# A change to a kernel

A Trainium2 kernel in Tile. Each change is traced through the code before it is run; then its result is given, and at the end why.

## The inputs

From the reference program:

~~~python
D_MODEL = 1024
BATCH = 1
SEQ = 1024
DEPTH = 2
DEC_BATCH = 1
DEC_SEQ = 32
PAST_LEN = 1024
CHUNK = 64
N_MIXERS = 2
N_SSM_LAYERS = (DEPTH + 1) // 2
N_ATTN_LAYERS = DEPTH // 2
SSM_GROUP = 16
SSM_GROUPS = D_MODEL // SSM_GROUP
SSM_STATE = 64
DT_MIN = 1e-3
DT_MAX = 1e-1
N_HEADS = 16
N_KV_HEADS = 4
HEAD_DIM = 64
ATTN_WIDTH = N_HEADS * HEAD_DIM
KV_WIDTH = N_KV_HEADS * HEAD_DIM
IDX_HEADS = 8
IDX_DIM = 64
TOPK_MAX = 256
Q_BLOCK = 128
ROT_DIM = HEAD_DIM // 4
ROPE_THETA = 500000.0
OFF_K = ATTN_WIDTH
OFF_V = OFF_K + KV_WIDTH
OFF_QI = OFF_V + KV_WIDTH
OFF_KI = OFF_QI + IDX_HEADS * IDX_DIM
OFF_WI = OFF_KI + IDX_DIM
IN_COLS = OFF_WI + IDX_HEADS
D_FF = 2816
CONV_W = 3
EPS = 1e-6
NEG = -1e30
kernel_name = "hybrid_s5_dsa_convffn_stream_step"
~~~

The reference program's inputs, by name, type and shape:

~~~text
x_prompt: float32 [1, 1024, 1024]
x_sample: float32 [1, 32, 1024]
state_ssm_re: float32 [1, 1, 64, 64]
state_ssm_im: float32 [1, 1, 64, 64]
cache_k: float32 [1, 1, 1024, 4, 64]
cache_v: float32 [1, 1, 1024, 4, 64]
cache_kidx: float32 [1, 1, 1024, 64]
cache_conv: float32 [2, 1, 2, 2816]
norm_mix: float32 [2, 1024]
norm_ffn: float32 [2, 1024]
ssm_lambda_re: float32 [1, 64, 64]
ssm_lambda_im: float32 [1, 64, 64]
ssm_log_dt: float32 [1, 64]
ssm_b_re: float32 [1, 64, 64, 16]
ssm_b_im: float32 [1, 64, 64, 16]
ssm_c_re: float32 [1, 64, 16, 64]
ssm_c_im: float32 [1, 64, 16, 64]
ssm_d: float32 [1, 1024]
ssm_w_glu: float32 [1, 1024, 2048]
ssm_b_glu: float32 [1, 2048]
attn_w_in: float32 [1, 1024, 2120]
attn_q_norm: float32 [1, 64]
attn_k_norm: float32 [1, 64]
attn_w_o: float32 [1, 1024, 1024]
ffn_w_up: float32 [2, 1024, 5632]
ffn_conv_w: float32 [2, 3, 2816]
ffn_conv_b: float32 [2, 2816]
ffn_w_down: float32 [2, 2816, 1024]
~~~

## The kernel

This version passes the check below. Parts that the changes do not touch are left out, as marked.

~~~python
import math
from contextlib import ExitStack, contextmanager
import numpy as np
import concourse.bass as bass
import concourse.tile as tile
from concourse import mybir
F32 = mybir.dt.float32
F32R = mybir.dt.float32r
I32 = mybir.dt.int32
AF = mybir.ActivationFunctionType
ALU = mybir.AluOpType
AX = mybir.AxisListType
PS = bass.MemoryType.PSUM
P = 128
D = 1024
KD = D // P
T = 1056
TP = 1024
TS = 32
BLK = 352
# ... lines 21 to 23 left out
EPS = 1e-6
MAGIC = 0x5F3759DF
MAGF = 12582912.0
class Trunk:
    def __init__(self, tc, ctx, I, O):
        self.tc, self.nc, self.I, self.O = tc, tc.nc, I, O
        nc = self.nc
        self.const = ctx.enter_context(tc.tile_pool(name="const", bufs=1))
        self.xp = ctx.enter_context(tc.tile_pool(name="xp", bufs=1))
        self.ident = self.const.tile([P, P], F32, name="ident")
# ... lines 34 to 38 left out
            self.load_vectors(c.enter_context(tc.tile_pool(name="vr", bufs=2)))
        self.xh, self.xl = [], []
    def open_dense(self, ctx):
        self.main = ctx.enter_context(self.tc.tile_pool(name="main", bufs=1))
        self.xt = self.main.tile([P, KD, T], F32, name="xt")
    def open_weights(self, ctx):
        self.open_psum(ctx)
        self.wr = ctx.enter_context(self.tc.tile_pool(name="wr", bufs=3, side="right"))
        self.wp = ctx.enter_context(self.tc.tile_pool(name="wp", bufs=4, side="right"))
# ... lines 48 to 54 stand in the diff
        nc, I = self.nc, self.I
        srcs = [
            ("norm_mix", I["norm_mix"].rearrange("l (k p) -> (l k) p", p=P)),
# ... lines 58 to 67 left out
        rows = [pool.tile([P, P], F32, tag="vrow", name="vrow", bufs=3) for _ in range(nt)]
        at = 0
        for name, s in srcs:
            self.voff[name] = at
            n, o = s.shape[0], 0
            while o < n:
                t, r = divmod(at, P)
                c = min(n - o, P - r)
                nc.scalar.dma_start(rows[t][r : r + c, :], s[o : o + c, :])
                o += c
                at += c
        for t in range(nt):
            n = min(P, total - t * P)
            ps = self.ps("aux")
            nc.tensor.transpose(ps[:, :n], rows[t][:n, :], self.ident[:n, :n])
            nc.vector.tensor_copy(self.vec[:, t * P : t * P + n], ps[:, :n])
# ... lines 84 to 98 stand in the diff
        nc.vector.tensor_sub(lo, raw, hi.bitcast(F32))
        return hi, lo
    def product(self, ps, terms):
        nc = self.nc
        n = len(terms)
        for i, (wh, wl, xh, xl) in enumerate(terms):
# ... lines 105 to 107 left out
    def rsqrt(self, y, m, tmp, iters=3):
        nc = self.nc
        yi = y.bitcast(I32)
        nc.vector.tensor_single_scalar(yi, m.bitcast(I32), 1, op=ALU.logical_shift_right)
        nc.vector.tensor_scalar(yi, yi, -1.0, float(MAGIC), op0=ALU.mult, op1=ALU.add)
        for _ in range(iters):
            nc.vector.tensor_mul(tmp, y, y)
            nc.vector.scalar_tensor_tensor(tmp, tmp, -0.5, m, op0=ALU.mult, op1=ALU.mult)
            nc.vector.scalar_tensor_tensor(y, tmp, 1.5, y, op0=ALU.add, op1=ALU.mult)
    def norm_block(self, b, gname, g0):
# ... lines 118 to 120 left out
        for k in range(KD):
            if k == 0:
                nc.scalar.activation(acc, self.xt[:, k, sl], AF.Square)
            else:
                sq = self.sm.tile([P, BLK], F32, tag="nsq", name="nsq")
                nc.scalar.activation(sq, self.xt[:, k, sl], AF.Square)
                nc.vector.tensor_add(acc, acc, sq)
        ps = self.ps("aux")
# ... lines 129 to 131 left out
        ms = self.sm.tile([P, 3], F32, tag="nms", name="nms")
        rs = self.sm.tile([P, 3], F32, tag="nrs", name="nrs")
        tm = self.sm.tile([P, 3], F32, tag="ntm", name="ntm")
# ... lines 135 to 139 left out
        pb = self.ps("aux")
# ... lines 141 to 151 left out
        nc, I = self.nc, self.I
# ... lines 153 to 163 left out
        nc, O = self.nc, self.O
# ... lines 165 to 176 left out
        sh = list(x.shape)
        k = pool.tile(sh, F32, tag="ek", name="ek")
        r = pool.tile(sh, F32, tag="er", name="er")
        q = pool.tile(sh, F32, tag="eq", name="eq")
# ... lines 181 to 192 left out
        nc.vector.scalar_tensor_tensor(dst, q, 1.0, ki.bitcast(F32), op0=ALU.add, op1=ALU.mult)
    def cmul(self, pool, orr, oi, xr, xi, yr, yi):
        nc = self.nc
        sh = list(xr.shape)
# ... lines 197 to 205 left out
    def ssm_loads(self, tmp):
        nc, I = self.nc, self.I
        G, N = 64, 64
# ... lines 209 to 230 left out
        for r, nm in enumerate(("re", "im", "re")):
            nc.sync.dma_start(bb[:, r], I["ssm_b_" + nm][0])
            nc.scalar.dma_start(cc[:, :, r], I["ssm_c_" + nm][0])
        return dict(lam=lam, ldt=ldt, hin=hin, dsk=dsk, gn=gn, bb=bb, cc=cc, x=x, xs=xs)
    def ssm_params(self, pool, tmp, ld):
        nc, I = self.nc, self.I
        G, N = 64, 64
# ... lines 238 to 259 left out
        t1 = tmp.tile(small, F32, name="t1")
# ... lines 261 to 274 left out
        pr = tmp.tile([G, 9, N], F32, name="pr")
# ... lines 276 to 331 left out
        st = tmp.tile(small, F32, name="st")
# ... lines 333 to 341 left out
        nc.vector.scalar_tensor_tensor(st, raf, kb, st, op0=ALU.mult, op1=ALU.add)
# ... lines 343 to 358 left out
        for dst, src, r0, perm, scale in (
            (bst, bb, 0, True, None), (bsw, bb, 1, True, None), (ca, cc, 0, False, sgn), (cb, cc, 1, False, None)):
# ... lines 361 to 376 left out
        ps = self.ps()
# ... lines 378 to 380 left out
        return dict(smt=smt, wo=wo, bst=bst, bsw=bsw, ca=ca, cb=cb, dg=dg)
# ... lines 382 to 386 left out
        nc, I = self.nc, self.I
        x, xs = ld["x"], ld["xs"]
        ss = tmp.tile([P, KD, 8], F32, name="ss")
        ms = tmp.tile([P, 9], F32, name="msx")
        rs = tmp.tile([P, 9], F32, name="rsx")
        tm = tmp.tile([P, 9], F32, name="tmx")
        nc.vector.memset(ms[:, 8:9], 1.0)
        for o in range(KD):
            junk = tmp.tile([P, 8, P], F32, tag="junk", name="junk", bufs=2)
# ... lines 396 to 398 left out
        junk = tmp.tile([P, 8, P], F32, tag="junk", name="junk", bufs=2)
# ... lines 400 to 420 left out
    def ssm(self):
        nc, I, O = self.nc, self.I, self.O
        C = 133
        with ExitStack() as ctx:
            self.open_psum(ctx)
            pool = ctx.enter_context(self.tc.tile_pool(name="ssm", bufs=1))
            with self.tc.tile_pool(name="ssmt", bufs=1) as tmp:
# ... lines 428 to 470 left out
                cp = wk.tile([P, 8, 9, 16], F32, tag="cp", name="cp", bufs=2)
# ... lines 472 to 486 left out
                kr = wk.tile([16, 8, P], F32, tag="kr", name="kr", bufs=1)
                for h in range(2):
                    ps = self.ps("aux")
# ... lines 490 to 501 left out
                    ps = self.ps("aux")
# ... lines 503 to 526 left out
                cos = wk.tile([P, 3, C], F32, tag="cos", name="cos", bufs=2)[:, :ng]
                sin = wk.tile([P, 3, C], F32, tag="sin", name="sin", bufs=2)[:, :ng]
# ... lines 529 to 548 left out
                nc.vector.tensor_mul(ga, v3(p1), w["cos"])
                nc.vector.tensor_mul(gb, v3(p2), w["sin"])
# ... lines 551 to 558 left out
                nc.vector.tensor_mul(pc[:, :, 1:], en, w["cos"])
                nc.vector.tensor_mul(pq[:, :, 1:], en, w["sin"])
# ... lines 561 to 564 left out
            def outputs(d, w):
                o, g0, ng, ut = w["o"], w["g0"], w["ng"], w["ut"]
                if g0 == 0:
                    yo[o] = wk.tile([P, 8, C], F32, tag="yo", name="yo", bufs=2)
                py = self.ps()
                for g in range(ng):
                    oy = py[:, g * C : (g + 1) * C]
                    nc.tensor.matmul(oy, d["tz"][:, g0 + g], ut[:, g], start=True, stop=False)
                    nc.tensor.matmul(oy, d["cp"][:, g0 + g, 1:9, :].rearrange("p d q -> p (d q)"), w["pc"][:, g, 0:C], start=False, stop=False)
                    nc.tensor.matmul(oy, d["cps"][:, g0 + g].rearrange("p d q -> p (d q)"), w["pq"][:, g, 0:C], start=False, stop=True)
                nc.scalar.copy(yo[o][:, g0 : g0 + ng], w["v3"](py))
            def rows(o):
                zo = wk.tile([P, 8, C], F32, tag="zo", name="zo", bufs=1)
                for i in range(8):
                    nc.sync.dma_start(zo[:, i, :], yo[o][16 * i : 16 * i + 16])
                nc.scalar.activation(zo, zo, AF.Gelu_apprx_tanh)
                self.xh.append(self.xp.tile([P, T], F32R, tag="xh", name="xh", bufs=KD))
                self.xl.append(self.xp.tile([P, T], F32R, tag="xl", name="xl", bufs=KD))
                for t0, t1, c0, c1 in ((0, TP, 0, 128), (TP, T, 129, 133)):
                    src = zo[:, :, c0:c1]
                    hi = self.xh[o][:, t0:t1].rearrange("p (c i) -> p i c", i=8)
                    lo = self.xl[o][:, t0:t1].rearrange("p (c i) -> p i c", i=8)
                    nc.scalar.copy(hi, src)
                    nc.vector.tensor_sub(lo, src, hi.bitcast(F32))
            subs = [(o, s) for o in range(KD) for s in range(3)]
            ops = {0: taps(0)}
# ... lines 591 to 608 left out
            ps = self.ps("aux")
            nc.tensor.matmul(ps[:, :P], pcf.rearrange("p f g -> p (f g)"), self.ident, start=True, stop=False)
            nc.tensor.matmul(ps[:, :P], psf.rearrange("p f g -> p (f g)"), swap, start=False, stop=True)
            fin = wk.tile([P, P], F32, name="fin")
            nc.vector.tensor_copy(fin, ps[:, :P])
            for f, nm in enumerate(("prompt", "sample")):
                nc.sync.dma_start(O["ssm_re_" + nm][0, 0], fin[64 * f : 64 * f + 64, 0:64])
                nc.sync.dma_start(O["ssm_im_" + nm][0, 0], fin[64 * f : 64 * f + 64, 64:128])
    def glu(self, after_block):
        nc, I = self.nc, self.I
# ... lines 619 to 626 stand in the diff
                    for ps, (hi, lo) in ((pa, wa), (pg, wg)):
                        self.product(ps[:, :BLK], [(hi[:, k], lo[:, k], self.xh[k][:, sl], self.xl[k][:, sl]) for k in range(KD)])
                    sg = gp.tile([P, BLK], F32, tag="sg", name="sg")
                    nc.scalar.activation(sg, pg[:, :BLK], AF.Sigmoid, bias=self.col("b_glu", KD + m))
                    nc.vector.scalar_tensor_tensor(sg, pa[:, :BLK], self.col("b_glu", m), sg, op0=ALU.add, op1=ALU.mult)
                    nc.vector.tensor_add(self.xt[:, m, sl], self.xt[:, m, sl], sg)
                    if m == KD - 1:
                        after_block(b)
    def project(self, ps, t, w, kw, a, b):
        o, n = self.toks[t]
        for k in range(KD):
            hi, lo = w[k // kw]
            c = k % kw
            xh, xl = self.xh[k][:, o : o + n], self.xl[k][:, o : o + n]
            self.nc.tensor.matmul(ps, xh, hi[:, c, a:b], start=(k == 0), stop=False)
            self.nc.tensor.matmul(ps, xh, lo[:, c, a:b], start=False, stop=False)
            self.nc.tensor.matmul(ps, xl, hi[:, c, a:b], start=False, stop=(k == KD - 1))
    def rotary(self, eng, pool, x, cos, sin, tag):
        cut = lambda v, a, b: v[(slice(None),) * (len(x.shape) - 1) + (slice(a, b),)]
        r = pool.tile(list(x.shape[:-1]) + [16], F32, tag=tag, name=tag, bufs=1)
        eng.tensor_mul(cut(r, 0, 8), cut(x, 8, 16), cut(sin, 0, 8))
        eng.tensor_mul(cut(r, 8, 16), cut(x, 0, 8), cut(sin, 8, 16))
        eng.tensor_mul(cut(x, 0, 16), cut(x, 0, 16), cos)
        eng.tensor_add(cut(x, 0, 16), cut(x, 0, 16), r)
# ... lines 651 to 654 left out
    def stack(self, dst, ps):
        nc = self.nc
        nc.scalar.copy(dst, ps)
        nc.vector.tensor_sub(dst[64:128], ps[64:128], dst[64:128].bitcast(F32))
    def attn_inputs(self, ctx):
        nc, I = self.nc, self.I
        tc = self.tc
# ... lines 662 to 674 stand in the diff
        self.rss = mp.tile([P, 4], F32, name="rss")
        sc = {i: mp.tile([P, ext[i]], F32, name=f"score{i}") for i in range(2, NT)}
        mask = {i: sc[i].bitcast(BF)[:, : ext[i]] for i in sc}
        m1 = mp.tile([P, 256], BF, name="mask1")
        nc.gpsimd.memset(m1, 0.0)
        nc.gpsimd.memset(m1[0:64, 192:256], -BIG)
        mask[1], mask[0] = m1, m1[:, 128:256]
        self.mask = mask
        with ExitStack() as pctx:
            cp = pctx.enter_context(tc.tile_pool(name="ac", bufs=1, side="left"))
            cos = cp.tile([P, NT, 16], F32, name="cos")
            sin = cp.tile([P, NT, 16], F32, name="sin")
            nc.scalar.dma_start(cos, I["c_cos"])
            nc.scalar.dma_start(sin, I["c_sin"])
            tabs = {}
            for nm, src in (("q", "attn_q_norm"), ("k", "attn_k_norm")):
                g = cp.tile([P, 64], F32, name=nm + "gain")
                nc.scalar.dma_start(g, I[src][0:1].to_broadcast([P, 64]))
                c = cp.tile([P, NT, 16], F32, name=nm + "cos")
                s = cp.tile([P, NT, 16], F32, name=nm + "sin")
                row = lambda a, b: g[:, a:b].rearrange("p (t c) -> p t c", t=1).to_broadcast([P, NT, b - a])
                nc.gpsimd.tensor_mul(c, cos, row(0, 16))
# ... lines 697 to 708 stand in the diff
        nc, I, O = self.nc, self.I, self.O
        NT = len(self.toks)
        ext = self.ext
        wi = ip.tile([P, NT, 8], F32, name="wi")
        kh = ip.tile([P, T], F32R, tag="kh", name="kh")
        kl = ip.tile([P, T], F32R, tag="kl", name="kl")
        ksh = ip.tile([P, TS], F32R, name="ksh")
        ksl = ip.tile([P, TS], F32R, name="ksl")
        qs = ip.tile([P, 8, TS], F32R, name="qs")
        tab = lambda v, t, n, h: v[:n, t : t + 1].to_broadcast([n, h, 16])
        def keys(t, ps):
            o, n = self.toks[t]
            ki = ip.tile([P, 2, 64], F32, tag="ki", name="ki", bufs=2)
            nc.scalar.copy(ki[:n], ps[:n, 0:64].rearrange("p (d c) -> p d c", d=1).to_broadcast([n, 2, 64]))
            nc.scalar.mul(wi[:n, t], ps[:n, 64:72], 8.0**-0.5)
            self.rotary(nc.vector, ip, ki[:n], tab(cos, t, n, 2), tab(sin, t, n, 2), "rki")
            nc.sync.dma_start((O["kidx_prompt"][0, 0, o : o + n] if t < 8 else O["kidx_sample"][0, 0]), ki[:n, 0])
            pt = self.ps("aux")
            nc.tensor.transpose(pt[:, :n], ki[:n].rearrange("p d c -> p (d c)"), self.ident[:n, :n])
            if t < 8:
                self.split_rows(kh[:, o : o + n], kl[:, o : o + n], pt[:, :n])
            else:
                self.split_rows(ksh, ksl, pt[:, :n])
        def queries(t, ps, h0):
            n = self.toks[t][1]
            qi = ip.tile([P, 4, 2, 64], F32, tag="qi", name="qi", bufs=2)
            nc.scalar.copy(qi[:n], ps[:n, :256].rearrange("p (h d c) -> p h d c", d=1, c=64).to_broadcast([n, 4, 2, 64]))
            self.rotary(nc.vector, ip, qi[:n].rearrange("p h d c -> p (h d) c"), tab(cos, t, n, 8), tab(sin, t, n, 8), "rqi")
            pt = self.ps("aux")
# ... lines 738 to 760 left out
        wk = [(0, 3), (3, 6), (6, 8)]
        wa = [self.weight(W[:, a:b, OQI + 256 : OKI + 72]) for a, b in wk]
# ... lines 763 to 787 left out
        ch = ip.tile([P, T], F32R, tag="kh", name="ch")
        cl = ip.tile([P, T], F32R, tag="kl", name="cl")
        for h in range(2):
            kr = ip.tile([P, 4, 2, 64], F32, tag="qi", name="kr", bufs=2)
            src = I["cache_kidx"][0, 0, 512 * h : 512 * h + 512].rearrange("(t p) c -> p t c", p=P)
            for d in range(2):
                nc.sync.dma_start(kr[:, :, d], src)
            pt = self.ps("aux")
            for j in range(4):
                nc.tensor.transpose(pt[:, j * P : (j + 1) * P], kr[:, j].rearrange("p d c -> p (d c)"), self.ident)
            self.split_rows(ch[:, 512 * h : 512 * h + 512], cl[:, 512 * h : 512 * h + 512], pt)
# ... lines 799 to 908 stand in the diff
                ps = self.ps()
# ... lines 910 to 936 stand in the diff
        def keys(g, sample):
# ... lines 938 to 948 stand in the diff
                if sample:
                    nc.sync.dma_start(kr[:TS, 8, d], kd[TP:T, hs])
            nc.sync.dma_start(vr[:, 0:8], tiles(cv[:, g] if sample else vd[0:TP, hs]))
            if sample:
                nc.sync.dma_start(vr[:TS, 8], vd[TP:T, hs])
            for t0 in range(0, nt, 4):
                ps = self.ps("t")
                t1 = min(t0 + 4, nt)
                e = min(n, t1 * P) - t0 * P
                for t in range(t0, t1):
                    m = min(P, n - t * P)
                    nc.tensor.transpose(ps[:, (t - t0) * P : (t - t0) * P + m], kr[:m, t].rearrange("p d c -> p (d c)"), self.ident[:m, :m])
                self.split_rows(kh[:, t0 * P : t0 * P + e], kl[:, t0 * P : t0 * P + e], ps[:, :e])
            for t0, t1, m in ((0, 8, P), (8, nt, TS)):
# ... lines 963 to 980 stand in the diff
            mx = ap.tile([P, 2, 4], F32, tag="mx", name="mx", bufs=3)
            n = len(qs)
            prs = []
            for j, q in enumerate(qs):
                pr = ap.tile([P, T], F32, tag="p", name="p", bufs=6)
                prs.append(pr)
                for c, (c0, c1) in enumerate(cuts):
# ... lines 988 to 998 left out
        def finish(pe, pd, n, cols, rsrc):
            t = ap.tile([P, 2, P], F32, tag="ot", name="ot", bufs=2)[:, :, :n]
            u = ap.tile([P, 2, P], F32, tag="ou", name="ou", bufs=2)[:, :, :n]
            nc.scalar.copy(t[0:64], pe[64:128])
            nc.scalar.copy(t[64:128], pd[0:64])
            nc.vector.tensor_add(u[0:64], pe[0:64], t[0:64])
            nc.vector.tensor_add(u[64:128], pd[64:128], t[64:128])
            nc.vector.tensor_mul(u, u, rsrc)
            k0, o = cols
# ... lines 1008 to 1014 stand in the diff
            for t0 in range(0, nk, per):
                ts = range(t0, min(t0 + per, nk))
                ps = self.ps("t")
                rows = min(P, x - t0 * P)
                for t in ts:
                    m = min(P, x - t * P)
                    for j, pr in enumerate(prs):
# ... lines 1022 to 1027 left out
                for t in ts:
                    m = min(P, x - t * P)
                    c = (t - t0) * w
                    nc.tensor.matmul(oc, vv[:m, t], ph[:m, c : c + w], start=(t == 0), stop=False)
                    nc.tensor.matmul(oc, vv[:m, t], pl[:m, c : c + w], start=False, stop=(t == nk - 1))
        def spread(sums):
            nc.vector.reciprocal(sums, sums)
# ... lines 1035 to 1041 stand in the diff
        live = {}
        def scores(g, i, par):
# ... lines 1044 to 1051 stand in the diff
                sums = ap.tile([P, 4], F32, tag="sums", name="sums", bufs=3)
                live[g, i] = dict(sums=sums)
            d = live[g, i]
            if i < 8:
                qs = [q[:, (2 * j + par) * P : (2 * j + par + 1) * P] for j in range(2)]
                o = 4 * i + par
                d[par] = softmax(qs, kh, kl, ext[i], mask[i], self.rsq[:, g, o : o + 3 : 2], d["sums"][:, par : 4 : 2])
                if par == 1:
                    d["L"] = spread(d["sums"])
            else:
                d[par] = softmax([q[:, 0:P]], kh, kl, T, mask[8], self.rss[:, g : g + 1], d["sums"][:, 0:1])
                nc.vector.reciprocal(d["sums"][:, 0:1], d["sums"][:, 0:1])
                L = ap.tile([P, 4, 64], F32, tag="L", name="L", bufs=2)[:, 0]
                nc.gpsimd.tensor_copy(L, d["sums"][:, 0:1].to_broadcast([P, 64]))
                d["L"] = L
        def outputs(g, i, par):
            d = live[g, i]
            vv = ops[g, i == 8][2]
            if par == 0:
                d["po"] = self.ps("o")
            po = d["po"]
# ... lines 1073 to 1086 stand in the diff
                for r in range(2):
# ... lines 1088 to 1102 stand in the diff
        for m in range(KD):
            hi, lo = self.weight(wo[:, :, m * P : (m + 1) * P])
            for b in range(NB):
                sl = slice(b * BLK, (b + 1) * BLK)
                ps = self.ps()
                self.product(ps[:, :BLK], [(hi[:, k], lo[:, k], self.xh[k][:, sl], self.xl[k][:, sl]) for k in range(KD)])
# ... lines 1109 to 1111 left out
    def ffn(self, layer, after_block=None):
        nc, I = self.nc, self.I
# ... lines 1114 to 1117 left out
        with ExitStack() as ctx:
# ... lines 1119 to 1121 left out
            def up(f):
# ... lines 1123 to 1181 left out
            ps = self.ps("aux")
# ... lines 1183 to 1187 left out
def trunk(tc, I, O):
    with ExitStack() as ctx:
# ... lines 1190 to 1192 left out
        with ExitStack() as attn:
            with ExitStack() as c:
                k.open_weights(c)
                with ExitStack() as n:
                    k.open_norm(n)
                    with tc.tile_pool(name="ld", bufs=1) as pool:
                        k.load_x(pool)
                    k.glu(lambda b: k.norm_block(b, "norm_ffn", 0))
                    k.ffn(0, lambda b: k.norm_block(b, "norm_mix", KD))
# ... lines 1202 to 1208 stand in the diff
            k.out_proj(lambda b: k.norm_block(b, "norm_ffn", KD))
            k.ffn(1)
            with tc.tile_pool(name="st", bufs=1) as pool:
                k.store_y(pool)
def host_constants():
    f = np.float32
    ident = np.eye(P, dtype=f)
# ... lines 1216 to 1241 left out
def kernel(**inputs):
# ... lines 1243 to 1247 left out
    arrays, I, O = {}, {}, {}
    for name, a in given.items():
        arrays[f"in_{name}_dram"] = a
        I[name] = nc.dram_tensor(f"in_{name}_dram", a.shape, mybir.dt.from_np(a.dtype), kind="ExternalInput").ap()
    for name, shape in _OUTS:
        O[name] = nc.dram_tensor(f"out_{name}_dram", shape, F32, kind="ExternalOutput").ap()
# ... lines 1254 to 1257 left out
~~~

## The check

Each version is built for the chip and then run in the instruction-level simulator with its race detector on. The run must end, and the outputs must be finite and agree with the reference within bounds. A version can fail by a data race, a semaphore race, a deadlock, NaN or inf, wrong values, a read of memory that it has not written, or a refusal by the build. The simulator fills memory that was never written with NaN and refuses most reads of bytes that still belong to an earlier tile. Tile gives a tile its slot at its first write; tiles of one tag take their slots in the order in which the code first writes them, while other ready work may be reordered; a deadlock over slots is found when the kernel is built.

## Change 1, to the kernel above

~~~diff
--- before.py
+++ after.py
@@ -48,7 +48,7 @@
     def open_norm(self, ctx):
         self.sm = ctx.enter_context(self.tc.tile_pool(name="sm", bufs=2))
     def ps(self, tag="mm"):
-        return self.psp.tile([P, 512], F32, tag=tag, name="ps_" + tag, bufs={"mm": 6, "aux": 2, "s": 3, "t": 2, "o": 2, "x": 1}[tag])
+        return self.psp.tile([P, 512], F32, tag=tag, name="ps_" + tag, bufs={"mm": 6, "aux": 2, "s": 3, "t": 4, "o": 1}[tag])
     def open_psum(self, ctx):
         self.psp = ctx.enter_context(self.tc.tile_pool(name="psp", bufs=1, space=PS))
     def load_vectors(self, pool):
@@ -84,15 +84,24 @@
     def col(self, name, i):
         o = self.voff[name] + i
         return self.vec[:, o : o + 1]
-    def weight(self, view, sh=None):
-        nc = self.nc
-        sh = sh or list(view.shape)
+    def weight(self, view, pool=False):
+        nc = self.nc
+        sh = list(view.shape)
         raw = self.wr.tile(sh, F32, tag="wraw", name="wraw")
-        if len(view.shape) == len(sh):
-            nc.sync.dma_start(raw, view)
+        nc.sync.dma_start(raw, view)
+        hi = self.wp.tile(sh, F32R, tag="whi", name="whi")
+        lo = self.wp.tile(sh, F32R, tag="wlo", name="wlo")
+        if pool:
+            self.pool_split(hi, lo, raw)
         else:
-            for k in range(sh[1]):
-                nc.sync.dma_start(raw[:, k], view[:, :, k])
+            nc.scalar.copy(hi, raw)
+            nc.vector.tensor_sub(lo, raw, hi.bitcast(F32))
+        return hi, lo
+    def weight_rows(self, view, sh):
+        nc = self.nc
+        raw = self.wr.tile(sh, F32, tag="wraw", name="wraw")
+        for k in range(sh[1]):
+            nc.sync.dma_start(raw[:, k], view[:, :, k])
         hi = self.wp.tile(sh, F32R, tag="whi", name="whi")
         lo = self.wp.tile(sh, F32R, tag="wlo", name="wlo")
         nc.scalar.copy(hi, raw)
@@ -619,8 +628,8 @@
         w = I["ssm_w_glu"][0].rearrange("(k g q) f -> q g k f", g=8, q=16)
         with self.tc.tile_pool(name="glu", bufs=2) as gp:
             for m in range(KD):
-                wa = self.weight(w[:, :, :, m * P : (m + 1) * P], [P, KD, P])
-                wg = self.weight(w[:, :, :, D + m * P : D + (m + 1) * P], [P, KD, P])
+                wa = self.weight_rows(w[:, :, :, m * P : (m + 1) * P], [P, KD, P])
+                wg = self.weight_rows(w[:, :, :, D + m * P : D + (m + 1) * P], [P, KD, P])
                 for b in range(NB):
                     sl = slice(b * BLK, (b + 1) * BLK)
                     pa, pg = self.ps(), self.ps()
@@ -662,13 +671,13 @@
         self.toks = self.token_tiles()
         NT = len(self.toks)
         self.ext = ext = [P * (i + 1) for i in range(8)] + [T]
-        BIG = float(2.0**100)
+        BIG = self.BIG = float(2.0**100)
         BF = mybir.dt.bfloat16
         W = I["attn_w_in"][0].rearrange("(k p) f -> p k f", p=P)
         OK, OV, OQI, OKI = 1024, 1280, 1536, 2048
         mp = ctx.enter_context(tc.tile_pool(name="mask", bufs=1))
         dp = ctx.enter_context(tc.tile_pool(name="spill", bufs=1, space=bass.MemoryType.DRAM))
-        self.qd = dp.tile([T, 1024], F32, name="qd")
+        self.qd = dp.tile([T, 4, 512], F32, name="qd")
         self.kd = dp.tile([T, 256], F32, name="kd")
         self.vd = dp.tile([T, 256], F32, name="vd")
         self.rsq = mp.tile([P, 4, NT * 4], F32, name="rsq")
@@ -697,12 +706,11 @@
                 nc.gpsimd.tensor_mul(s[:, :, 0:8], sin[:, :, 0:8], row(8, 16))
                 nc.gpsimd.tensor_mul(s[:, :, 8:16], sin[:, :, 8:16], row(0, 8))
                 tabs[nm] = (g, c, s)
+            self.project_kv(cp, W[:, :, OK:OQI], tabs["k"])
             self.index_scores(cp, W, OQI, OKI, cos, sin, sc)
-            self.select(cp, sc, mask, BIG)
-            self.project_heads(cp, W, OK, tabs["k"], self.kd, 0, None)
-            self.project_heads(cp, W, OV, None, self.vd, 0, None)
+            self.select(mp, cp, sc)
             for g in range(4):
-                self.project_heads(cp, W, 256 * g, tabs["q"], self.qd, 256 * g, g)
+                self.project_q(cp, W[:, :, 256 * g : 256 * g + 256], tabs["q"], g)
             for h in range(4):
                 nc.sync.dma_start(self.rss[TS * h : TS * h + TS], self.rsq[0:TS, :, 32 + h])
     def index_scores(self, ip, W, OQI, OKI, cos, sin, sc):
@@ -799,110 +807,142 @@
         logits(qs, TS, 8, 8, 0, [(c, c + 512, ch[:, c : c + 512], cl[:, c : c + 512]) for c in (0, 512)] + [(TP, T, ksh, ksl)], True)
         for t in range(2, 8):
             nc.gpsimd.memset(sc[t][0:64, ext[t] - 64 : ext[t]], -1e30)
-    def select(self, wk, sc, mask, BIG):
+    def select(self, mp, wk, sc):
         nc = self.nc
         ext = self.ext
         BF = mybir.dt.bfloat16
         K = 256.0
-        sets = {"v": [2, 3, 4, 6], "a": [5, 7, 8]}
-        rows = lambda t: self.toks[t][1]
-        junk = lambda nm, t: wk.tile([P, T], BF, tag="r", name=nm, bufs=3)[: rows(t), : ext[t]]
-        st = {}
-        for e, ts in sets.items():
-            n = len(ts)
-            f = lambda nm, dt=F32: wk.tile([P, n], dt, tag=f"{nm}_{e}", name=f"{nm}_{e}", bufs=1)
-            d = dict(cnt=f("cnt"), key=f("key", I32), m=f("m", I32), cand=f("cand", I32), up=f("up", I32), n=n, ts=ts)
-            nc.vector.memset(d["cnt"], 0.0)
-            if e == "a":
-                d["thr"] = f("thr")
-                for i, t in enumerate(ts):
-                    nc.vector.memset(d["thr"][:, i : i + 1], 2 * K - ext[t])
-                d["mn"] = f("mn", I32)
-                d["df"] = f("df")
-            st[e] = d
-        def count(e, d, first):
-            for i, t in enumerate(d["ts"]):
-                n = rows(t)
-                c = d["cnt"][:n, i : i + 1]
-                if e == "v":
-                    thr = 0.0 if first else d["cand"].bitcast(F32)[:n, i : i + 1]
-                    nc.vector.tensor_scalar(junk("jv", t), sc[t][:n], thr, 0.0, op0=ALU.is_ge, op1=ALU.add, accum_out=c)
+        TOP = -(2**31)
+        ts = [2, 3, 4, 6, 7, 5, 8]
+        n = len(ts)
+        high, low = 5, 4
+        f = lambda nm, dt=F32: mp.tile([P, n], dt, name=nm)
+        cnt, key, m, cand, up, val, need = f("cnt"), f("key", I32), f("m", I32), f("cand", I32), f("up", I32), f("val", I32), f("need")
+        nc.vector.memset(cnt, 0.0)
+        thr, sg = {}, {}
+        for c in (high, low):
+            thr[c], sg[c] = f(f"thr{c}"), f(f"sg{c}", I32)
+            nc.vector.memset(thr[c][:, 0:c], K)
+            for i in range(c, n):
+                nc.vector.memset(thr[c][:, i : i + 1], 2 * K - ext[ts[i]])
+        half = {}
+        kh = wk.tile([P, T], F32, tag="kh", name="half").bitcast(BF)
+        q0, q1 = (wk.tile([P, 512], F32, tag="q", name="half", bufs=2).bitcast(BF) for _ in range(2))
+        for t, v in ((2, q0[:, 0:384]), (3, q1[:, 0:512]), (4, q0[:, 384:1024]), (6, kh[:, 0:896]), (7, kh[:, 896:1920])):
+            half[t] = v
+            nc.vector.tensor_copy(v, sc[t].bitcast(BF)[:, 1 : 2 * ext[t] : 2])
+        junk = [wk.tile([P, T], BF, tag="r", name="junk", bufs=3) for _ in range(2)]
+        def count(c, first):
+            for i, t in enumerate(ts):
+                r = self.toks[t][1]
+                x = sc[t][:r] if i >= c or c == low else half[t]
+                o = cnt[:r, i : i + 1]
+                j = junk[i >= c][:r, : ext[t]]
+                y = cand.bitcast(F32)[:r, i : i + 1]
+                if i < c:
+                    nc.vector.tensor_scalar(j, x, 0.0 if first else y, 0.0, op0=ALU.is_ge, op1=ALU.add, accum_out=o)
                 else:
-                    bias = 0.0 if first else d["cand"].bitcast(F32)[:n, i : i + 1]
-                    nc.scalar.activation(junk("ja", t), sc[t][:n], AF.Sign, bias=bias, accum_out=c)
-        def passed(e, d, mul):
-            if e == "v":
-                nc.vector.tensor_scalar(d["up"], d["cnt"], K, mul, op0=ALU.is_ge, op1=ALU.mult)
-            else:
-                nc.vector.tensor_sub(d["df"], d["cnt"], d["thr"])
-                nc.vector.tensor_scalar(d["up"], d["df"], 0.0, mul, op0=ALU.is_ge, op1=ALU.mult)
-        TOP = -(2**31)
-        for e, d in st.items():
-            count(e, d, True)
-            passed(e, d, 1.0)
-            nc.vector.tensor_single_scalar(d["key"], d["up"], 31, op=ALU.logical_shift_left)
-            nc.vector.tensor_scalar_sub(d["m"], d["up"], 1.0)
-            nc.vector.tensor_single_scalar(d["m"], d["m"], TOP, op=ALU.bitwise_or)
-            if e == "a":
-                nc.vector.tensor_single_scalar(d["mn"], d["m"], TOP, op=ALU.bitwise_xor)
+                    nc.scalar.activation(j, x, AF.Sign, bias=0.0 if first else y, accum_out=o)
+        count(high, True)
+        nc.vector.tensor_tensor(up, cnt, thr[high], op=ALU.is_ge)
+        nc.vector.tensor_single_scalar(key, up, 31, op=ALU.logical_shift_left)
+        nc.vector.tensor_scalar_sub(m, up, 1.0)
+        nc.vector.tensor_single_scalar(m, m, TOP, op=ALU.bitwise_or)
+        for c in (high, low):
+            nc.vector.tensor_copy(sg[c][:, 0:c], m[:, 0:c])
+            nc.vector.tensor_single_scalar(sg[c][:, c:n], m[:, c:n], TOP, op=ALU.bitwise_xor)
         for bit in range(30, -1, -1):
-            for e, d in st.items():
-                nc.vector.scalar_tensor_tensor(
-                    d["cand"], d["key"], 1 << bit, d["m" if e == "v" else "mn"], op0=ALU.bitwise_or, op1=ALU.bitwise_xor)
-                count(e, d, False)
-                passed(e, d, float(1 << bit))
-                nc.vector.tensor_tensor(d["key"], d["key"], d["up"], op=ALU.bitwise_or)
-        for e, d in st.items():
-            val = wk.tile([P, d["n"]], I32, tag=f"val_{e}", name="val", bufs=1)
-            need = wk.tile([P, d["n"]], F32, tag=f"need_{e}", name="need", bufs=1)
-            nc.vector.memset(need, 0.0)
-            def above():
-                for i, t in enumerate(d["ts"]):
-                    n = rows(t)
-                    nc.vector.tensor_scalar(
-                        junk("ab", t), sc[t][:n], val.bitcast(F32)[:n, i : i + 1], 0.0, op0=ALU.is_gt, op1=ALU.add, accum_out=need[:n, i : i + 1])
-            nc.vector.tensor_tensor(val, d["key"], d["m"], op=ALU.bitwise_xor)
+            c = high if bit >= 16 else low
+            nc.vector.scalar_tensor_tensor(cand, key, 1 << bit, sg[c], op0=ALU.bitwise_or, op1=ALU.bitwise_xor)
+            count(c, False)
+            nc.vector.tensor_tensor(up, cnt, thr[c], op=ALU.is_ge)
+            nc.vector.scalar_tensor_tensor(key, up, bit, key, op0=ALU.logical_shift_left, op1=ALU.bitwise_or)
+        nc.vector.tensor_tensor(val, key, m, op=ALU.bitwise_xor)
+        self.found = {}
+        for i, t in enumerate(ts):
+            r = self.toks[t][1]
+            cols = lambda v: v[:r, i : i + 1]
+            self.found[t] = dict(sc=sc[t][:r], val=cols(val), need=cols(need), key=cols(key), m=cols(m), up=cols(up), half=i >= low)
+    def make_mask(self, t, tile):
+        nc = self.nc
+        if t not in self.found:
+            return
+        BF = mybir.dt.bfloat16
+        d = self.found[t]
+        n, x = self.toks[t][1], self.ext[t]
+        sc, need = d["sc"], d["need"]
+        v = d["val"].bitcast(F32)
+        ge, c = tile().bitcast(BF), tile()[:n, :x]
+        gt, eq = ge[:n, 0:x], ge[:n, T : T + x]
+        def above():
+            nc.vector.tensor_scalar(gt, sc, v, 0.0, op0=ALU.is_gt, op1=ALU.add, accum_out=need)
+        above()
+        if d["half"]:
+            nc.vector.tensor_scalar(d["up"], need, 256.0, 1.0, op0=ALU.is_ge, op1=ALU.mult)
+            nc.vector.tensor_tensor(d["key"], d["key"], d["up"], op=ALU.add)
+            nc.vector.tensor_tensor(d["val"], d["key"], d["m"], op=ALU.bitwise_xor)
             above()
-            if e == "a":
-                nc.vector.tensor_scalar(d["up"], need, K, 1.0, op0=ALU.is_ge, op1=ALU.mult)
-                nc.vector.tensor_tensor(d["key"], d["key"], d["up"], op=ALU.add)
-                nc.vector.tensor_tensor(val, d["key"], d["m"], op=ALU.bitwise_xor)
-                above()
-            nc.vector.tensor_scalar(need, need, -BIG, K * BIG, op0=ALU.mult, op1=ALU.add)
-            for i, t in enumerate(d["ts"]):
-                n, x = rows(t), ext[t]
-                v = val.bitcast(F32)[:n, i : i + 1]
-                eq, le = junk("eq", t), junk("le", t)
-                c = wk.tile([P, T], F32, tag="kh", name="cum")[:n, :x]
-                nc.vector.tensor_scalar(eq, sc[t][:n], v, BIG, op0=ALU.is_equal, op1=ALU.mult)
-                nc.vector.tensor_scalar(le, sc[t][:n], v, -BIG, op0=ALU.is_le, op1=ALU.mult)
-                nc.vector.tensor_tensor_scan(c, eq, eq, 0.0, op0=ALU.add, op1=ALU.max)
-                nc.vector.scalar_tensor_tensor(eq, c, need[:n, i : i + 1], eq, op0=ALU.is_le, op1=ALU.mult)
-                nc.vector.tensor_add(mask[t][:n], eq, le)
-        for j in range(1, 4):
-            nc.sync.dma_start(mask[8][32 * j : 32 * j + 32], mask[8][0:32])
-    def project_heads(self, wk, W, c0, tab, dst, d0, g):
+        nc.vector.tensor_scalar(need, need, -1.0, 256.0, op0=ALU.mult, op1=ALU.add)
+        nc.vector.tensor_scalar(eq, sc, v, 1.0, op0=ALU.is_equal, op1=ALU.mult)
+        nc.vector.tensor_tensor_scan(c, eq, eq, 0.0, op0=ALU.add, op1=ALU.max)
+        nc.vector.scalar_tensor_tensor(eq, c, need, eq, op0=ALU.is_le, op1=ALU.mult)
+        nc.gpsimd.tensor_add(eq, gt, eq)
+        nc.gpsimd.tensor_scalar(self.mask[t][:n], eq, self.BIG, -self.BIG, op0=ALU.mult, op1=ALU.add)
+        if t == 8:
+            for j in range(1, 4):
+                nc.sync.dma_start(self.mask[8][32 * j : 32 * j + 32], self.mask[8][0:32])
+    def pool_split(self, hi, lo, x):
+        nc = self.nc
+        nc.gpsimd.tensor_scalar(hi, x, 1.0, 0.0, op0=ALU.mult, op1=ALU.add)
+        nc.gpsimd.tensor_sub(lo, x, hi.bitcast(F32))
+    def project_kv(self, wk, W, tab):
         nc, O = self.nc, self.O
-        w = [self.weight(W[:, 4 * j : 4 * j + 4, c0 : c0 + 256]) for j in range(2)]
-        eng = nc.vector if g is None else nc.gpsimd
-        rs = wk.tile([P, 36], F32, tag="krs", name="krs", bufs=1) if g is None else self.rsq[:, g]
+        gain, cos, sin = tab
+        w = [self.weight(W[:, 2 * j : 2 * j + 2]) for j in range(4)]
+        ss = wk.tile([P, 36], F32, tag="ss", name="ss", bufs=2)
+        rs = wk.tile([P, 36], F32, tag="krs", name="krs", bufs=1)
+        tm = wk.tile([P, 36], F32, tag="tm", name="tm", bufs=2)
+        rows = lambda v: v[0, 0].rearrange("t h c -> t (h c)")
+        for a in range(0, 9, 3):
+            raw = wk.tile([P, 3, 4, 64], F32, tag="raw", name="raw", bufs=3)
+            if a == 6:
+                nc.gpsimd.memset(raw[:, 2], 1.0)
+            for t in range(a, a + 3):
+                o, n = self.toks[t]
+                ps = self.ps()
+                self.project(ps[:n], t, w, 2, 0, 512)
+                nc.scalar.copy(raw[:n, t - a].rearrange("p h c -> p (h c)"), ps[:n, 0:256])
+                v = wk.tile([P, 256], F32, tag="r", name="v", bufs=3)
+                nc.scalar.copy(v[:n], ps[:n, 256:512])
+                nc.sync.dma_start(self.vd[o : o + n], v[:n])
+                nc.sync.dma_start(rows(O["v_prompt"])[o : o + n] if t < 8 else rows(O["v_sample"]), v[:n])
+            r3 = raw.rearrange("p t h c -> p (t h) c")
+            sq = wk.tile([P, 12, 64], F32, tag="kl", name="sq")
+            s, r = (v[:, 4 * a : 4 * a + 12] for v in (ss, rs))
+            nc.scalar.activation(sq, r3, AF.Square)
+            nc.vector.tensor_reduce(s, sq, axis=AX.X, op=ALU.add)
+            nc.vector.tensor_scalar(s, s, 1.0 / 64.0, EPS, op0=ALU.mult, op1=ALU.add)
+            self.rsqrt(r, s, tm[:, 4 * a : 4 * a + 12])
+            nc.gpsimd.tensor_mul(r3[:, :, 16:64], r3[:, :, 16:64], gain[:, 16:64].rearrange("p (t c) -> p t c", t=1).to_broadcast([P, 12, 48]))
+            bc = lambda v: v[:, a : a + 3].rearrange("p t (h c) -> p t h c", h=1).to_broadcast([P, 3, 4, 16])
+            self.rotary(nc.gpsimd, wk, raw, bc(cos), bc(sin), "rqk")
+            nc.gpsimd.tensor_mul(r3, r3, r.rearrange("p (t c) -> p t c", c=1).to_broadcast([P, 12, 64]))
+            fl = raw.rearrange("p t h c -> p t (h c)")
+            n = 3 if a < 6 else 2
+            for d in (self.kd, rows(O["k_prompt"])):
+                nc.sync.dma_start(d[a * P : (a + n) * P].rearrange("(t p) c -> p t c", p=P), fl[:, 0:n])
+            if a == 6:
+                for d in (self.kd[TP:T], rows(O["k_sample"])):
+                    nc.sync.dma_start(d, fl[0:TS, 2])
+    def project_q(self, wk, W, tab, g):
+        nc = self.nc
+        gain, cos, sin = tab
+        w = [self.weight(W[:, 4 * j : 4 * j + 4], True) for j in range(2)]
         ss = wk.tile([P, 36], F32, tag="ss", name="ss", bufs=2)
         tm = wk.tile([P, 36], F32, tag="tm", name="tm", bufs=2)
-        raws = []
-        def out(a, raw):
-            fl = raw.rearrange("p t h c -> p t (h c)")
-            n = 3 if a < 6 else 2
-            dsts = [(dst[0:TP, d0 : d0 + 256], dst[TP:T, d0 : d0 + 256])]
-            for nm, col in (("k", 1024), ("v", 1280)):
-                if c0 == col:
-                    dsts.append((O[nm + "_prompt"][0, 0].rearrange("t h c -> t (h c)"), O[nm + "_sample"][0, 0].rearrange("t h c -> t (h c)")))
-            for p, s in dsts:
-                nc.sync.dma_start(p[a * P : (a + n) * P].rearrange("(t p) c -> p t c", p=P), fl[:, 0:n])
-                if a == 6:
-                    nc.sync.dma_start(s, fl[0:TS, 2])
         for a in range(0, 9, 3):
             raw = wk.tile([P, 3, 4, 64], F32, tag="raw", name="raw", bufs=3)
-            if a == 6 and tab is not None:
+            if a == 6:
                 nc.gpsimd.memset(raw[:, 2], 1.0)
             for t in range(a, a + 3):
                 n = self.toks[t][1]
@@ -910,27 +950,20 @@
                 self.project(ps[:n, :256], t, w, 4, 0, 256)
                 nc.scalar.copy(raw[:n, t - a].rearrange("p h c -> p (h c)"), ps[:n, :256])
             r3 = raw.rearrange("p t h c -> p (t h) c")
-            if tab is not None:
-                gain, cos, sin = tab
-                sq = wk.tile([P, 12, 64], F32, tag="kl", name="sq")
-                nc.scalar.activation(sq, r3, AF.Square)
-                nc.vector.tensor_reduce(ss[:, 4 * a : 4 * a + 12], sq, axis=AX.X, op=ALU.add)
-                eng.tensor_mul(r3[:, :, 16:64], r3[:, :, 16:64], gain[:, 16:64].rearrange("p (t c) -> p t c", t=1).to_broadcast([P, 12, 48]))
-                bc = lambda v: v[:, a : a + 3].rearrange("p t (h c) -> p t h c", h=1).to_broadcast([P, 3, 4, 16])
-                self.rotary(eng, wk, raw, bc(cos), bc(sin), "rqk")
-            raws.append((a, raw))
-            if tab is None or g is not None:
-                out(a, raw)
-        if tab is not None:
-            m = 64.0 if g is None else 1.0
-            nc.vector.tensor_scalar(ss, ss, 1.0 / m, 64.0 * EPS / m, op0=ALU.mult, op1=ALU.add)
-            self.rsqrt(rs, ss, tm)
-            if g is None:
-                for a, raw in raws:
-                    r3 = raw.rearrange("p t h c -> p (t h) c")
-                    nc.vector.tensor_mul(r3, r3, rs[:, 4 * a : 4 * a + 12].rearrange("p (t c) -> p t c", c=1).to_broadcast([P, 12, 64]))
-                    out(a, raw)
-    def attend(self, ap):
+            sq = wk.tile([P, 12, 64], F32, tag="kl", name="sq")
+            nc.scalar.activation(sq, r3, AF.Square)
+            nc.vector.tensor_reduce(ss[:, 4 * a : 4 * a + 12], sq, axis=AX.X, op=ALU.add)
+            nc.gpsimd.tensor_mul(r3[:, :, 16:64], r3[:, :, 16:64], gain[:, 16:64].rearrange("p (t c) -> p t c", t=1).to_broadcast([P, 12, 48]))
+            bc = lambda v: v[:, a : a + 3].rearrange("p t (h c) -> p t h c", h=1).to_broadcast([P, 3, 4, 16])
+            self.rotary(nc.gpsimd, wk, raw, bc(cos), bc(sin), "rqk")
+            for t in range(a, a + 3):
+                o, n = self.toks[t]
+                q = wk.tile([P, 4, 2, 64], F32R, tag="qi", name="qp", bufs=2)
+                self.pool_split(q[:, :, 0], q[:, :, 1], raw[:, t - a])
+                nc.sync.dma_start(self.qd[o : o + n, g], q[:n].rearrange("p h d c -> p (h d c)").bitcast(F32))
+        nc.vector.tensor_scalar_add(ss, ss, 64.0 * EPS)
+        self.rsqrt(self.rsq[:, g], ss, tm)
+    def attend(self, kp, ap):
         nc, I = self.nc, self.I
         ext, mask, qd, kd, vd = self.ext, self.mask, self.qd, self.kd, self.vd
         ck, cv = I["cache_k"][0, 0], I["cache_v"][0, 0]
@@ -938,11 +971,11 @@
             hs = slice(64 * g, 64 * g + 64)
             n = T if sample else TP
             nt = -(-n // P)
-            kh = ap.tile([P, T], F32R, tag="kh", name="kh", bufs=2)
-            kl = ap.tile([P, T], F32R, tag="kl", name="kl", bufs=2)
-            vv = ap.tile([P, 9, 128], F32R, tag="vv", name="vv", bufs=2)
-            kr = ap.tile([P, 9, 2, 64], F32, tag="kr", name="kr", bufs=1)
-            vr = ap.tile([P, 9, 64], F32, tag="vr", name="vr", bufs=1)
+            kh = kp.tile([P, T], F32R, tag="kh", name="kh", bufs=2)
+            kl = kp.tile([P, T], F32R, tag="kl", name="kl", bufs=2)
+            vv = kp.tile([P, 9, 128], F32R, tag="vv", name="vv", bufs=2)
+            kr = kp.tile([P, 9, 2, 64], F32, tag="kr", name="kr", bufs=1)
+            vr = kp.tile([P, 9, 64], F32, tag="vr", name="vr", bufs=1)
             tiles = lambda v: v.rearrange("(t p) c -> p t c", p=P)
             for d in range(2):
                 nc.sync.dma_start(kr[:, 0:8, d], tiles(ck[:, g] if sample else kd[0:TP, hs]))
@@ -963,18 +996,17 @@
                 if t1 > t0:
                     v = vr[:m, t0:t1]
                     nc.scalar.copy(vv[:m, t0:t1, 0:64], v)
-                    nc.vector.tensor_sub(vv[:m, t0:t1, 64:128], v, vv[:m, t0:t1, 0:64].bitcast(F32))
+                    nc.gpsimd.tensor_sub(vv[:m, t0:t1, 64:128], v, vv[:m, t0:t1, 0:64].bitcast(F32))
             return kh, kl, vv
         def queries(g, i):
             o, n = self.toks[i]
-            qr = ap.tile([P, 4, 2, 64], F32, tag="qr", name="qr", bufs=2)
-            for d in range(2):
-                nc.sync.dma_start(qr[:n, :, d], qd[o : o + n, 256 * g : 256 * g + 256].rearrange("t (h c) -> t h c", c=64))
+            qr = kp.tile([P, 4, 128], F32, tag="qr", name="qr", bufs=2)
+            nc.sync.dma_start(qr[:n], qd[o : o + n, g].rearrange("t (h c) -> t h c", c=128))
             ps = self.ps("t")
             for h in range(4):
-                nc.tensor.transpose(ps[:, h * n : (h + 1) * n], qr[:n, h].rearrange("p d c -> p (d c)"), self.ident[:n, :n])
-            q = ap.tile([P, 512], F32R, tag="q", name="q", bufs=2)
-            self.stack(q[:, : 4 * n], ps[:, : 4 * n])
+                nc.tensor.transpose(ps[:, h * n : (h + 1) * n], qr[:n, h], self.ident[:n, :n])
+            q = kp.tile([P, 512], F32R, tag="q", name="q", bufs=2)
+            nc.scalar.copy(q[:, : 4 * n], ps[:, : 4 * n])
             return q
         def softmax(qs, kh, kl, x, m, scale, sums):
             cuts = [(c, min(c + 512, x)) for c in range(0, x, 512)]
@@ -1008,7 +1040,7 @@
             for j in range(2):
                 hi, lo = self.xh[k0 + j][:, o : o + n], self.xl[k0 + j][:, o : o + n]
                 nc.scalar.copy(hi, u[:, j])
-                nc.vector.tensor_sub(lo, u[:, j], hi.bitcast(F32))
+                nc.gpsimd.tensor_sub(lo, u[:, j], hi.bitcast(F32))
         def values(prs, vv, oc, x, w):
             nk = -(-x // P)
             per = 512 // (P * len(prs))
@@ -1035,7 +1067,9 @@
             L = ap.tile([P, 4, 64], F32, tag="L", name="L", bufs=2)
             nc.gpsimd.tensor_copy(L, sums.rearrange("p (h c) -> p h c", c=1).to_broadcast([P, 4, 64]))
             return L
-        steps = [(g, i) for g in range(4) for i in range(9)]
+        XT = "t"
+        ORDER = [0, 1, 2, 3, 8, 4, 5, 6, 7]
+        steps = [(g, i) for g in range(4) for i in ORDER]
         units = [(g, i, par) for g, i in steps for par in ((0, 1) if i < 8 else (0,))]
         ops = {(0, False): keys(0, False)}
         qops = {steps[0]: queries(*steps[0])}
@@ -1044,8 +1078,6 @@
             step = steps.index((g, i))
             if par == 0 and step + 1 < len(steps):
                 qops[steps[step + 1]] = queries(*steps[step + 1])
-            if par == 0 and i == 5:
-                ops[g, True] = keys(g, True)
             q = qops[g, i]
             kh, kl, _ = ops[g, i == 8]
             if par == 0:
@@ -1073,14 +1105,14 @@
             if i < 8:
                 values(d[par], vv, po[:, 256 * par : 256 * par + 256], ext[i], 256)
                 if par == 1:
-                    pr = self.ps("x")
+                    pr = self.ps(XT)
                     for j in range(2):
                         nc.tensor.transpose(pr[:, j * P : (j + 1) * P], d["L"][:, 2 * j : 2 * j + 2].rearrange("p h c -> p (h c)"), self.ident)
                     pj = lambda v: v.rearrange("p (j q) -> p j q", j=2)
                     finish(pj(po[:, 0:256]), pj(po[:, 256:512]), P, (2 * g, i * P), pj(pr[:, 0:256]))
             else:
                 values(d[par], vv, po[:, 0:P], T, P)
-                px = self.ps("x")
+                px = self.ps(XT)
                 nc.tensor.transpose(px[0:64, 0:P], d["L"], self.ident)
                 rr = ap.tile([P, 2, TS], F32, tag="rr", name="rr", bufs=1)
                 pv = lambda v: v.rearrange("p (j r q) -> p r j q", r=2, q=TS)
@@ -1088,15 +1120,21 @@
                     nc.scalar.copy(rr[64 * r : 64 * r + 64], pv(px[0:64, 0:P])[:, r])
                 o = pv(po[:, 0:P])
                 finish(o[:, 0], o[:, 1], TS, (2 * g, TP), rr)
-        prev = None
-        for u in units:
-            scores(*u)
-            if prev is not None:
-                outputs(*prev)
-                if prev[1:] == (7, 1) and prev[0] < 3:
-                    ops[prev[0] + 1, False] = keys(prev[0] + 1, False)
-            prev = u
-        outputs(*prev)
+        DEPTH = 1
+        scratch = lambda: ap.tile([P, T], F32, tag="p", name="ms", bufs=6)
+        self.make_mask(ORDER[0], scratch)
+        for j, u in enumerate(units + [None] * DEPTH):
+            if u is not None:
+                if u[0] == u[2] == 0 and u[1] != ORDER[-1]:
+                    self.make_mask(ORDER[ORDER.index(u[1]) + 1], scratch)
+                scores(*u)
+            if j >= DEPTH:
+                v = units[j - DEPTH]
+                outputs(*v)
+                if v[1:] == (ORDER[1], 0):
+                    ops[v[0], True] = keys(v[0], True)
+                if v[1:] == (ORDER[6], 0) and v[0] < 3:
+                    ops[v[0] + 1, False] = keys(v[0] + 1, False)
     def out_proj(self, after_block):
         nc, I = self.nc, self.I
         wo = I["attn_w_o"][0].rearrange("(k p) f -> p k f", p=P)
@@ -1202,7 +1240,8 @@
                 k.attn_inputs(attn)
             with ExitStack() as c:
                 k.psp = c.enter_context(tc.tile_pool(name="psa", bufs=1, space=PS))
-                k.attend(c.enter_context(tc.tile_pool(name="at", bufs=1)))
+                kp = c.enter_context(tc.tile_pool(name="kq", bufs=1, side="right"))
+                k.attend(kp, c.enter_context(tc.tile_pool(name="at", bufs=1)))
         with ExitStack() as c:
             k.open_weights(c)
             k.open_norm(c)
~~~

### Trace

1. Hunks in order.
- `ps`: PSUM tags become `"t": 4, "o": 1`; "x" is dropped.
- `weight` gains `pool`; `weight_rows` takes the per-k DMA form; `glu` calls it.
- `attn_inputs`: `self.BIG`; `qd` becomes [T, 4, 512]; `project_kv` moves ahead of `index_scores`; `select(mp, cp, sc)`; `project_q` per group.
- `select`: one set of seven columns, bf16 high halves in tags "kh" and "q", state tiles in `mp`.
- `make_mask`: masks built inside `attend` from tag "p" scratch.
- `project_kv` and `project_q` replace `project_heads`; `pool_split` on GpSimd.
- `attend`: pool `kq` on the right; tile 8 runs after tile 3; key loads at new points; some subtractions go to GpSimd.

2. PSUM room. In `psa`, s 3 + t 4 + o 1 = 8 banks. In `psp`, mm 6 + aux 2 = 8. Every printed use of "x" now reads `XT = "t"`. It fits.

3. Can `o` with one slot lock? `po` is first written by `values` at par 0 and last read by `finish`, at par 1 for tiles 0 to 7 and at par 0 for tile 8. The next `po` is written by later code. `finish` needs `pr`, a "t" tile, after the `values` chunks, whose readers are earlier. The wait goes only to earlier code, so no cycle.

4. `weight`. With `pool` false it is the old path. `weight_rows` runs `raw[:, k]` for k 0..7 as before. With `pool` true, `pool_split` reads `raw` and writes `hi`, `lo`, all SBUF, which GpSimd may touch. `hi` is F32R, written by `x*1+0`, and `lo` is taken from the `hi` actually stored, so hi+lo holds the value if the write rounds to F32R as the ScalarE copy does. The Trainium skill does not say otherwise.

5. `project_kv`. W is columns 1024 to 1536, so each view is [P, 2, 512]: 4096 bytes, the size of [P, 8, 128]. Four weights are live and `wp` has `bufs=4`. `project(..., 2, 0, 512)` takes w[k // 2], c = k % 2: k=0 gives (0,0), k=5 (2,1), k=7 (3,1). An output of 512 fp32 is exactly one bank.
Trip a=0: tiles 0 to 2, K columns to `raw`, V to `v`, then `vd` and the output. Trip a=6: `memset(raw[:, 2], 1.0)` precedes the 32-row copy, so rows 32 to 127 are finite for Square. `ss` columns 4a to 4a+11 are written before they are read. s/64 + EPS equals the old `1/m`, `64 EPS/m` with m=64. Row stores: n=2 at a=6 covers 768 to 1024, then rows TP to T. `kd`, `vd` and four outputs are complete.

6. `project_q`. Every row of `raw` is written (memset at a=6), so `pool_split(q[:, :, 0], q[:, :, 1], ...)` over 128 rows reads no fill. The DMA moves [n, 512] as F32 to `qd[o:o+n, g]`. In `attend`, `qr[:n, h]` is hi then lo, so the transpose puts hi in partitions 0-63 and lo in 64-127, which is what `stack` formed. `rsq` is the rsqrt of ss + 64 EPS, as the old m=1 gave.

7. `select`, buffers. q0 is 1024 bf16: 0:384 (tile 2) and 384:1024, 640 wide (tile 4). q1 0:512 is tile 3. kh is 2112 bf16: 0:896 (tile 6), 896:1920, 1024 wide (tile 7). All widths equal `ext`. Whether tag "q" is already in this pool lies in lines left out. The two junk tiles take two of the three "r" slots; nothing later in `select` asks for that tag.

8. Are counts on halves exact? `1 : 2*ext : 2` picks the upper 16 bits. For bit 30 to 16 a positive `cand` has zero low bits; a negative one, key xor all ones, has low bits all ones. So x >= cand is decided by the upper half in both cases. bf16 widens exactly. Only the zero test can misplace tiny negatives truncated to -0, a negligible case.

9. Tile 7 changes engine at bit 15. ts = [2,3,4,6,7,5,8]; its index is 4, below `high`=5, so is_ge against K; at `low`=4 it takes Sign against 512-1024. `sg[4]` flips its sign bit, and `thr[4]` matches. The top half is that of the 256th value; if the Sign test then rejects every low bit, the key is that value or its lower neighbour, and `half=i >= low` marks 7, 5, 8 for the +1 step that set "a" had. `tensor_copy` of m moves only -2^31 and -1, both exact in fp32, so VectorE's fp32 path as the Trainium skill's VectorE page states it does no harm. `up << bit` or'ed into key is a pure bit operation, for bit 0 too.

10. `make_mask`, values. `gt` in columns 0:x, `eq` in T:T+x of a 2112-wide bf16 view: disjoint. The scan counts ties in fp32 `c`; `eq` keeps those up to 256 - need. gt + eq is 0 or 1, so the mask is -2^100 or 0, as before. `need` is written by `accum_out` over the rows then read, so the lost memset leaves no fill. The mask overlays `sc`; its write follows all `sc` reads of one tile, and Tile orders that. For tile 8, 32 rows then three DMAs fill the others.

11. Are masks ready? `make_mask` runs at g=0, par=0 for the next entry: at (0,1) tile 2, (0,3) tile 8, (0,8) tile 4, (0,6) tile 7. Each precedes its `scores`. `mp` belongs to `attn`, so `found` outlives `cp`. Tag "p": previous unit 2, scratch 2, current 2, six slots; outputs that free the previous two need none of the later ones.

12. Key loads. keys(g, True) follow outputs (1,0), before scores on 8. keys(g+1, False) follow outputs (g,5,0) while (g, False) still serves 6 and 7. Does a second slot exist? `bufs=2`; (g, True) ended with outputs (g,8,0), emitted after scores (4,0), earlier. The free slot is that one, from the free pool. Then (g+1, True) takes the (g, False) slot after outputs (g,7,1). Last trip: g=3 loads no next. With `[None]` the last unit (3,7,1) gets its outputs.

13. GpSimd additions in `keys` (`vv`) and `finish` (`lo`) read `vr`, `u` and SBUF hi. The SBUF page's shared-port lock costs time only. No PSUM operand among them.

14. `kq` only moves tiles out of `at`, on the right side after the weights close; growth in `mp` is a few hundred bytes. `self.xp` also takes tiles late while inner pools are open, so late `mp` tiles are no new pattern.

15. Weighing. No fault was followed to a failure. Riskiest new access: the early keys(g+1, False) into a pair of slots, closed by `bufs=2` with tile 8 done at position 4 of ORDER. Left over: the unseen "q" tag and F32R rounding on GpSimd. The forecast is a pass.

Verdict before the run: it passes the check (chance of passing: 77 in 100).

### Result

The version passed the check.

## Why change 1 passed

A near version was refused by the build:

~~~text
ValueError: I-13647: Engine Pool is invalid for TensorScalarPtr instruction. Must be DVE. A scalar_tensor_tensor runs only on the Vector engine (DVE), and the compiler refuses the program. Use nc.vector.scalar_tensor_tensor
  line 713, in attn_inputs: self.project_q(cp, W[:, :, 256 * g : 256 * g + 256], tabs["q"], g)
  line 946, in project_q: w = [self.weight(W[:, 4 * j : 4 * j + 4], True) for j in range(2)]
  line 95, in weight: self.pool_split(hi, lo, raw)
  line 903, in pool_split: nc.gpsimd.scalar_tensor_tensor(lo, x, 1.0, hi.bitcast(F32), op0=ALU.mult, op1=ALU.subtract)
~~~

From that version to this one (the hunks that bear on the fault; 4 others are left out):

~~~diff
--- before.py
+++ after.py
@@ -901,5 +895,5 @@
         nc = self.nc
         nc.gpsimd.tensor_scalar(hi, x, 1.0, 0.0, op0=ALU.mult, op1=ALU.add)
-        nc.gpsimd.scalar_tensor_tensor(lo, x, 1.0, hi.bitcast(F32), op0=ALU.mult, op1=ALU.subtract)
+        nc.gpsimd.tensor_sub(lo, x, hi.bitcast(F32))
     def project_kv(self, wk, W, tab):
         nc, O = self.nc, self.O
~~~

The version holds because everything moved to the Pool engine takes a form that the build accepts there and touches SBUF only. The easiest place to break was the new helper `pool_split`, reached from `weight(..., True)` in `project_q`. Its second instruction is `nc.gpsimd.tensor_sub(lo, x, hi.bitcast(F32))`, a plain two-tensor operation.

The near version had `nc.gpsimd.scalar_tensor_tensor(lo, x, 1.0, hi.bitcast(F32), op0=ALU.mult, op1=ALU.subtract)` in that place. It computes the same x - hi, yet the build stopped with "Engine Pool is invalid for TensorScalarPtr instruction. Must be DVE". The rule comes from the message: a scalar_tensor_tensor runs only on the Vector engine. The other scalar_tensor_tensor calls in the printed code, in `rsqrt`, `select` and `make_mask` among them, are on `nc.vector`.

Four other hunks between the near version and this one are not printed. The message says nothing about them; the build stopped at `pool_split`. That the new `select` and the F32 spill are sound is shown by the passing run alone.

On a chip. No chip run of this version is shown, and a pass in the simulator leaves that open.

The trace in hindsight. The forecast was right. Step 4 decided it, but only in part: it closed `pool_split` with "all SBUF, which GpSimd may touch", which tests memory and not whether Pool accepts each instruction, the point on which the near version fell. Step 13 has the same gap.

Step 8 holds in "Only the zero test can misplace tiny negatives truncated to -0": the slice keeps the upper 16 bits unchanged, so the only nonzero values that become -0 are negative subnormals whose upper half is 0x8000.

Step 7 left the "q" tag to unseen lines, step 4 the F32R rounding to a condition; step 14 gave `mp` growth without a sum. The pass settles that the build found room and that the values agree in the simulator.

To carry over. When elementwise work moves to the Pool engine, check each instruction form against what the build accepts on that engine, as well as that its operands lie outside PSUM: `tensor_sub` passed where an equivalent `scalar_tensor_tensor` was refused.
